# Modulated normalisation, attention and recurrent mixers, and gated feed-forward layers

A Trainium2 kernel in raw Bass, and a series of changes to it. Each change is traced through the code, then its result is given.

The program records instructions into five `Queue` lists, `PE`, `AC`, `DV`, `GP` and `SP`, and replays each list on its engine. A signalled instruction adds one to its queue's semaphore, and `link` also makes an instruction wait for the last signalled one of its own queue. `lin` and `lin_deep` work through weight slabs held as high and low float32r parts in `WR`, and `mm3` adds three products per tile in PSUM, with `bank_free` guarding the reuse of a bank. The generators made by `mod_columns` fill the modulation columns in `MODS` between the slabs of `lin`, reading weights that are fetched into two `place` buffers. `norm` squares `X` into two scratch halves and sums them with a ones matmul, and `barrier()` joins all queues except `SP`.

## The inputs

The reference program's inputs, by name, type and shape:

~~~text
x: float32 [1, 256, 1024]
c: float32 [1, 1024]
ctx: float32 [1, 256, 1024]
c_ctx: float32 [1024]
w_mod: float32 [2, 1024, 9216]
b_mod: float32 [2, 9216]
ffn_in: float32 [2, 2, 1024, 5632]
ffn_out: float32 [2, 2, 2816, 1024]
even_w_in: float32 [1, 1024, 2688]
even_w_out: float32 [1, 1024, 1024]
q_gain: float32 [1, 64]
k_gain: float32 [1, 64]
rwkv_mu: float32 [1, 2, 1920]
rwkv_w0: float32 [1, 2, 512]
rwkv_w2: float32 [1, 2, 64, 512]
rwkv_a0: float32 [1, 2, 512]
rwkv_a2: float32 [1, 2, 64, 512]
rwkv_g2: float32 [1, 128, 512]
rwkv_k_k: float32 [1, 512]
rwkv_k_a: float32 [1, 512]
rwkv_r_k: float32 [1, 8, 64]
rwkv_gn_w: float32 [1, 512]
rwkv_gn_b: float32 [1, 512]
odd_w_in: float32 [1, 1024, 1536]
odd_w_out: float32 [1, 1024, 1024]
sink: float32 [1, 16]
final_gain: float32 [1024]
c_2: float32 [1, 1024]
ctx_2: float32 [1, 256, 1024]
c_ctx_2: float32 [1024]
w_ada_2: float32 [2, 1024, 6144]
b_ada_2: float32 [2, 6144]
g_mix_2: float32 [2, 1024]
g_ffn_2: float32 [2, 1024]
w_in_2: float32 [2, 1024, 6656]
b_gate_2: float32 [2, 3072]
w_a_2: float32 [2, 512, 1024]
lam_2: float32 [2, 4, 64]
subln_g_2: float32 [2, 128]
w_b_2: float32 [2, 512, 1024]
rpb_2: float32 [2, 8, 15, 31]
w_c_2: float32 [2, 512, 1024]
w_out_2: float32 [2, 1024, 1024]
w_up_2: float32 [2, 1024, 5632]
conv_w_2: float32 [2, 3, 5632]
conv_b_2: float32 [2, 5632]
w_down_2: float32 [2, 2816, 1024]
g_final_2: float32 [1024]
~~~

## The kernel

This version passes the check below. Parts that the changes do not touch are left out, as marked.

~~~python
from contextlib import ExitStack
import math
import numpy as np
import concourse.bass as bass
from concourse import mybir
F32 = mybir.dt.float32
F32R = mybir.dt.float32r
ALU = mybir.AluOpType
ACT = mybir.ActivationFunctionType
AXX = mybir.AxisListType.X
P = 128
D = 1024
KD = 8
FF = 2816
KF = 22
NT = 512
EPS = 1e-6
GN_EPS = 64e-5
LAT = (0, 256)
CTX = (256, 512)
EB = math.exp(-0.5)
class Queue:
    def __init__(self, sem):
        self.sem = sem
        self.n = 0
        self.ops = []
        self.past = {}
    def wait(self, toks):
        for t in toks:
            if t is None:
                continue
            if isinstance(t, list):
                self.wait(t)
                continue
            s, v = t
            if self.past.get(id(s), 0) < v:
                self.past[id(s)] = v
                self.ops.append(lambda e, s=s, v=v: e.wait_ge(s, v))
    def put(self, fn, after=(), signal=True):
        self.wait(after)
        if signal:
            self.n += 1
            self.ops.append(lambda e: fn(e).then_inc(self.sem, 1))
            return (self.sem, self.n)
        self.ops.append(fn)
        return None
    def link(self, fn, after=()):
        return self.put(fn, [(self.sem, self.n)] + list(after))
    def now(self):
        return (self.sem, self.n)
    def replay(self, e):
        for f in self.ops:
            f(e)
CST = {}
# ... lines 55 to 62 left out
NCST = _at
NW = 28160
PAIR = 12288
XTRA = 26112
VEC = {}
# ... lines 68 to 76 left out
NVEC = _at
def constants():
    c = np.zeros((P, NCST), np.float32)
    def put(name, a):
        o, w = CST[name]
        a = np.asarray(a, np.float32)
        assert a.shape[1] == w, name
        c[:a.shape[0], o:o + w] = a
# ... lines 85 to 103 left out
    a1 = np.tile(np.repeat(ang, 2, axis=1), (1, 2)).T
# ... lines 105 to 107 left out
    a2 = np.tile(a2, (1, 2)).T
# ... lines 109 to 127 left out
    two = lambda a: np.tile(a, (2, 1))
# ... lines 129 to 137 left out
def program(nc, A, out, dbg=None):
    ctx = ExitStack()
    with ctx:
        def sb(name, shape):
            return ctx.enter_context(nc.sbuf_tensor(name, shape, F32))
        def sem(name):
            return ctx.enter_context(nc.semaphore(name))
        banks = [ctx.enter_context(nc.psum_tensor(f"bank{i}", [P, 512], F32)) for i in range(8)]
        PE, AC, DV, GP, SP = (Queue(sem("s_" + n)) for n in ("pe", "act", "dve", "pool", "sp"))
        X = sb("X", [P, KD, NT])
        with nc.sbuf_tensor("HF", [P, KD, NT], F32) as HF:
            pass
        HH = ctx.enter_context(nc.sbuf_tensor("HH", [P, KD, NT], F32R))
        with nc.sbuf_tensor("H", [P, KD, NT], F32) as H:
            pass
        HL = ctx.enter_context(nc.sbuf_tensor("HL", [P, KD, NT], F32R))
        NS = 3
        ring = [sb(f"ring{i}", [P, 4, 512]) for i in range(NS)]
        with nc.sbuf_tensor("W", [P, NW], F32) as W:
            pass
        WR = ctx.enter_context(nc.sbuf_tensor("WR", [P, NW], F32R))
        cst = sb("cst", [P, NCST])
        vec = sb("vec", [P, NVEC])
        MODS = [sb("MOD0", [P, 72, 2]), sb("MOD1", [P, 72, 2])]
# ... lines 162 to 172 left out
        def C(name, a=0, b=None, p0=0, p1=P):
            o, w = CST[name]
            return cst[p0:p1, o + a:o + (w if b is None else b)]
        def Vc(name, j=0, p0=0, p1=P):
            return vec[p0:p1, VEC[name][0] + j:VEC[name][0] + j + 1]
# ... lines 178 to 186 left out
        def pair(i):
            o = PAIR + 4096 * (plan[i][6] % 2)
            return [WR[:, o + 2048 * j:o + 2048 * j + 2048].rearrange("p (k c) -> p k c", k=4) for j in range(2)]
        def load_ahead():
            while st_["dma"] < len(plan) and plan[st_["dma"]][4] <= st_["raw_epoch"]:
# ... lines 192 to 195 left out
                i = j % NS
                SP.wait([freed.get(j - NS)])
                s_ring_n[i] += 16 * len(plan[j][0])
                for src, k0, c0 in plan[j][0]:
# ... lines 200 to 204 left out
        def split_ahead(upto):
            load_ahead()
            while st_["split"] < len(plan) and plan[st_["split"]][3] <= st_["epoch"]:
# ... lines 208 to 220 left out
                load_ahead()
        def slab(parts, kc, w, kind="split"):
            i = st_["i"]
            st_["i"] += 1
# ... lines 225 to 235 left out
        def done_slab(i, tok):
            if plan[i][5] == "raw":
                freed[i] = tok
            else:
                pair_last[plan[i][6] % 2] = tok
        def release(raw=None):
            st_["epoch"] += 1
            if raw is not None:
                st_["raw_epoch"] += 1
                for i in range(NS):
                    freed[raw - i] = [PE.now(), DV.now(), AC.now()]
        bank_n = [0]
        bank_free = [None] * 8
        busy = set()
        def take():
            while True:
                b = bank_n[0] % 8
                bank_n[0] += 1
                if b not in busy:
                    return b
        def mm(o, l, r, start, stop, after=(), signal=False):
            return PE.put(lambda e: e.matmul(o, l, r, start=start, stop=stop, skip_group_check=True),
                          after, signal)
        def mm3(o, l, r, start, stop, after=(), signal=False):
            mm(o, l[0], r[0], start, False, after)
            mm(o, l[0], r[1], False, False)
            return mm(o, l[1], r[0], False, stop, (), signal)
        def lin(wt, groups, K, rhs, ntok, rhs_ready, consume, bg=None):
            for gi, cols in enumerate(groups):
                bs = [take() for _ in cols]
                busy.update(bs)
                k0 = 0
                while k0 < K:
                    kc = min(4, K - k0)
                    runs = []
                    for m, c in enumerate(cols):
                        if runs and runs[-1][0] + runs[-1][1] == c:
                            runs[-1][1] += P
                        else:
                            runs.append([c, P, m * P])
                    si, ready = slab([(wt[k0 * P:(k0 + kc) * P, c:c + w], 0, o) for c, w, o in runs],
                                     kc, P * len(cols))
                    hi, lo = pair(si)
                    PE.wait([ready])
                    tok = None
                    for m, b in enumerate(bs):
                        if k0 == 0:
                            PE.wait([bank_free[b]])
                        for k in range(kc):
                            last = k0 + k == K - 1
                            sig = last or (m == len(bs) - 1 and k == kc - 1)
                            rh, rl = rhs(k0 + k)
                            t = mm3(banks[b][:, 0:ntok], (hi[:, k, m * P:(m + 1) * P], lo[:, k, m * P:(m + 1) * P]),
                                    (rh[:, 0:ntok], rl[:, 0:ntok]), k0 + k == 0, last,
                                    [rhs_ready[k0 + k]] if rhs_ready else (), sig)
                            if last:
                                sum_squares(1)
                                bank_free[b] = consume(gi, m, banks[b], t)
                                busy.discard(b)
                            if sig:
                                tok = t
                    done_slab(si, tok)
                    k0 += kc
                    if bg:
                        next(bg, None)
                        next(bg, None)
        def lin_tm(wt, c0, width, K, lhs, tiles, lhs_ready, consume):
            bs = [take() for _ in tiles]
            for k0 in range(0, K, 4):
                si, ready = slab([(wt[k0 * P:(k0 + 4) * P, c0:c0 + width], 0, 0)], 4, width)
                hi, lo = pair(si)
                PE.wait([ready])
                for m, b in enumerate(bs):
                    if k0 == 0:
                        PE.wait([bank_free[b]])
                    for k in range(4):
                        last = k0 + k == K - 1
                        sig = last or (m == len(bs) - 1 and k == 3)
                        lh, ll = lhs(k0 + k)
                        cs = slice(tiles[m] * P, (tiles[m] + 1) * P)
                        t = mm3(banks[b][:, 0:width], (lh[:, cs], ll[:, cs]), (hi[:, k, 0:width], lo[:, k, 0:width]),
                                k0 + k == 0, last, [lhs_ready[k0 + k]] if lhs_ready else (), sig)
                        if last:
                            bank_free[b] = consume(m, banks[b], t)
                        if sig:
                            tok = t
                done_slab(si, tok)
        def lin_deep(wt, src, src_ready, ntok, consume):
            bs = [take() for _ in range(8)]
            free = [PE.now()] * 8
            rd = {}
            def part(k):
                q = k % 8
                t = act(HH[:, q, 0:ntok], src[:, k, 0:ntok], ACT.Copy, [src_ready[k], free[q]])
                rd[k] = tt(HL[:, q, 0:ntok], src[:, k, 0:ntok], HH[:, q, 0:ntok].bitcast(F32), ALU.subtract, [t])
            for k in range(4):
                part(k)
            for k0 in range(0, KF, 2):
                si, ready = slab([(wt[(k0 + q) * P:(k0 + q + 1) * P, 512 * h:512 * h + 512], 2 * q + h, 0)
                                  for q in range(2) for h in range(2)], 4, 512)
                for k in (k0 + 4, k0 + 5):
                    if k < KF:
                        part(k)
                hi, lo = pair(si)
                PE.wait([ready])
                for m, b in enumerate(bs):
                    if k0 == 0:
                        PE.wait([bank_free[b]])
                    for q in range(2):
                        k = k0 + q
                        cs = (2 * q + m // 4, slice((m % 4) * P, (m % 4) * P + P))
                        last = k == KF - 1
                        sig = last or (m == 7 and q == 1)
                        t = mm3(banks[b][:, 0:ntok], (hi[:, cs[0], cs[1]], lo[:, cs[0], cs[1]]),
                                (HH[:, k % 8, 0:ntok], HL[:, k % 8, 0:ntok]), k == 0, last, [rd[k]], sig)
                        if last:
                            sum_squares(1, bs[0])
                            bank_free[b] = consume(m, banks[b], t)
                free[k0 % 8] = free[(k0 + 1) % 8] = t
                done_slab(si, t)
        def chunks(c0, n, per=4):
            a = [c0 + P * i for i in range(n)]
            return [a[i:i + per] for i in range(0, n, per)]
        def act(o, i, f, after=(), **kw):
            return AC.link(lambda e: e.activation(o, i, f, **kw), after)
        def tt(o, a, b, op, after=(), q=None):
            return (q or DV).link(lambda e: e.tensor_tensor(o, a, b, op), after)
        def stt(o, a, s, b, op0, op1, after=()):
            return DV.link(lambda e: e.scalar_tensor_tensor(out=o, in0=a, scalar=s, in1=b, op0=op0, op1=op1), after)
        def ts(o, a, s1, s2, op0, op1=None, after=(), q=None):
            if op1 is None:
                return (q or DV).link(lambda e: e.tensor_scalar(o, a, s1, None, op0), after)
            return (q or DV).link(lambda e: e.tensor_scalar(o, a, s1, s2, op0, op1), after)
        def copy(o, a, after=(), q=None):
            return (q or DV).link(lambda e: e.tensor_copy(o, a), after)
        def recip(o, a, after=()):
            return DV.link(lambda e: e.reciprocal(o, a), after)
        def barrier():
            ts_ = [q.now() for q in (PE, AC, DV, GP)]
            for q in (PE, AC, DV, GP):
                q.wait(ts_)
            return ts_
        def debug(name, ap):
            if dbg is None or name not in dbg or st_["planning"]:
                return
            b = barrier()
            o = nc.dram_tensor("dbg_" + name, tuple(ap.shape), F32, kind="ExternalOutput").ap()
            dbg[name] = "dbg_" + name
            SP.wait(b)
            SP.wait([(s_cp[i], cp_n[i]) for i in range(4) if cp_n[i]])
            n_dbg[0] += 16
            SP.ops.append(lambda e: e.dma_start(o, ap).then_inc(s_dbg, 16))
            SP.ops.append(lambda e, v=n_dbg[0]: e.wait_ge(s_dbg, v))
            if all(v for k, v in dbg.items()):
                raise Stop
        n_dbg = [0]
        s_dbg = sem("s_dbg") if dbg is not None else None
        def wv(off, shape):
            n = 1
            for v in shape:
                n *= v
            v = W[:, off:off + n]
            if len(shape) == 2:
                v = v.rearrange("p (a b) -> p a b", a=shape[0])
            elif len(shape) == 3:
                v = v.rearrange("p (a b c) -> p a b c", a=shape[0], b=shape[1])
            return v
        tk_ = {}
        def load(dst, src, s):
            SP.ops.append(lambda e: e.dma_start(dst, src).then_inc(s, 16))
            return (s, 16)
        skew = nc.dram_tensor("skew", (16, 7, 64, 31), F32, kind="Internal").ap()
        t_skew = (s_skew, 256)
        t_vec, t_cst = (s_in[0], 16), (s_in[3], 16)
        def start():
            for q in (PE, AC, DV, GP, SP):
                q.n, q.ops, q.past = 0, [], {}
            st_.update(i=0, epoch=0, split=0, dma=0, raw_epoch=0)
            bank_n[0] = 0
            bank_free[:] = [None] * 8
            freed.clear()
            s_ring_n[:] = [0] * NS
            pair_last[:] = [None] * 2
            cp_n[:] = [0] * 4
            mod_n[:] = [0, 0]
            busy.clear()
            sq_.update(todo=[], k=0, bank=None)
            b_tok2[:] = [None, None]
            load(vec[:, :], A["vec"], s_in[0])
            t_x = load(X[:, :, 0:256], A["x"].rearrange("p (k n) -> p k n", k=KD), s_in[1])
            t_ctx = load(X[:, :, 256:512], A["ctx"].rearrange("p (k n) -> p k n", k=KD), s_in[2])
            load(cst[:, :], A["cst"], s_in[3])
            t_sink = load(bc[:, 0:16], A["sink"].partition_broadcast(P), s_in[4])
            t_lam = load(bc[:, 16:528], A["lam"].partition_broadcast(P), s_in[5])
            ins = [t_vec, t_cst, t_x, t_ctx, t_sink, t_lam]
            AC.wait(ins)
            DV.wait(ins)
            GP.wait(ins)
            PE.wait([t_cst])
        def mod_columns(wt, nmod, bias, src, plan_, MOD):
            steps = nmod * 4
            place = [wv(PAIR + 8192 + 2048 * i, [8, 256]) for i in range(2)]
            acc = [wv(24576 + 512 * i, [2, 256]) for i in range(2)]
            used = [None, None]
            summed = [None, None]
            there = {}
            sums = {}
            def fetch(q):
                if q < steps:
                    GP.wait([used[q % 2]])
                    mod_n[q % 2] += 16
                    GP.ops.append(lambda e: e.dma_start(
                        place[q % 2], wt[:, q * 256:(q + 1) * 256].rearrange("(k p) c -> p k c", p=P))
                        .then_inc(s_mod[q % 2], 16))
                    there[q] = (s_mod[q % 2], mod_n[q % 2])
            fetch(0)
            fetch(1)
            a = act(silc[:, :, :], vec[:, VEC[src][0]:VEC[src][0] + 16].rearrange("p (h k) -> p k h", h=2),
                    ACT.Silu, [t_vec, DV.now(), GP.now()])
            for q in range(steps + 1):
                if q < steps:
                    sums[q] = []
                    for h in range(2):
                        o = acc[q % 2][:, h, :]
                        ts(o, place[q % 2][:, 0, :], silc[:, 0, h:h + 1], None, ALU.mult, None,
                           [there[q], a, summed[q % 2]] + b_tok2)
                        for k in range(1, 8):
                            t = stt(o, place[q % 2][:, k, :], silc[:, k, h:h + 1], o, ALU.mult, ALU.add)
                        sums[q].append(t)
                    used[q % 2] = sums[q]
                    fetch(q + 2)
                if q > 0:
                    c = 2 * (q - 1)
                    b = take()
                    PE.wait([bank_free[b], t_cst] + sums[q - 1])
                    for m in range(2):
                        for h in range(2):
                            t = mm(banks[b][:, 2 * m + h:2 * m + h + 1],
                                   acc[(q - 1) % 2][:, h, m * P:(m + 1) * P], C("ones", 0, 1), True, True, (),
                                   m == 1 and h == 1)
                    summed[(q - 1) % 2] = t
                    o = VEC[bias][0] + c
                    bv = vec[:, o:o + 2].rearrange("p (n o) -> p n o", o=1).to_broadcast([P, 2, 2])
                    t = tt(MOD[:, c:c + 2, :], banks[b][:, 0:4].rearrange("p (n o) -> p n o", o=2), bv,
                           ALU.add, [t])
                    bank_free[b] = t
                    idx = c // 8
                    if c % 8 == 6 and idx in plan_:
                        kind, gain = plan_[idx]
                        m = MOD[:, idx * 8:idx * 8 + 8, :]
                        if kind == "half":
                            ts(m, m, 0.5, None, ALU.mult)
                        else:
                            ts(m, m, 1.0, None, ALU.add)
                            if gain:
                                o = VEC[gain][0]
                                g = vec[:, o:o + 8].rearrange("p (n o) -> p n o", o=1).to_broadcast([P, 8, 2])
                                tt(m, m, g, ALU.mult)
                yield
        def rstd(dst, bank, cols, scale, eps, tok):
            t = ts(dst, bank[:, 0:cols], scale, eps, ALU.mult, ALU.add, [tok])
            free = t
            t = act(dst, dst, ACT.Sqrt, [t])
            return recip(dst, dst, [t]), free
        def square(k, ntok, tok):
            s = wv(24576 + 512 * (k % 2), [512])
            sq_["todo"].append((k, s[:, 0:ntok], act(s[:, 0:ntok], X[:, k, 0:ntok], ACT.Square,
                                                     [tok, b_tok2[k % 2]])))
            sq_["k"] = k + 1
        def sum_squares(lag, b=None):
            while len(sq_["todo"]) > lag:
                k, s, a = sq_["todo"].pop(0)
                if k == 0:
                    sq_["bank"] = take() if b is None else b
                    busy.add(sq_["bank"])
                b = sq_["bank"]
                b_tok2[k % 2] = mm(banks[b][:, 0:s.shape[1]], C("ones"), s, k == 0, k == KD - 1,
                                   [a, bank_free[b], t_cst], True)
        def norm(ntok):
            rs = wv(25600, [512])
            for k in range(sq_["k"], KD):
                square(k, ntok, DV.now())
                sum_squares(1)
            sum_squares(0)
            b = sq_["bank"]
            busy.discard(b)
            sq_["k"] = 0
            t, bank_free[b] = rstd(rs[:, 0:ntok], banks[b], ntok, 1.0 / D, EPS, b_tok2[1])
            return rs, t
        sq_ = {"todo": [], "k": 0, "bank": None}
        b_tok2 = [None, None]
        MOD_ = [MODS[0]]
        def modnorm(ntok, i_shift, i_scale, before=None):
            MOD = MOD_[0]
            pe0 = PE.now()
            rs, t = norm(ntok)
            if before:
                before()
            toks = []
            for k in range(KD):
                t = tt(H[:, k, 0:ntok], X[:, k, 0:ntok], rs[:, 0:ntok], ALU.mult, [pe0, t])
                for h, (a, z) in enumerate((LAT, CTX)):
                    if a < ntok:
                        u = act(H[:, k, a:z], H[:, k, a:z], ACT.Identity, [t],
                                scale=MOD[:, i_scale * 8 + k, h:h + 1], bias=MOD[:, i_shift * 8 + k, h:h + 1])
                u = act(HH[:, k, 0:ntok], H[:, k, 0:ntok], ACT.Copy)
                toks.append(tt(HL[:, k, 0:ntok], H[:, k, 0:ntok], HH[:, k, 0:ntok].bitcast(F32), ALU.subtract, [u]))
            return toks
        def split_h(n, ntok):
            r = []
            for k in range(n):
                u = act(HH[:, k, 0:ntok], H[:, k, 0:ntok], ACT.Copy)
                r.append(tt(HL[:, k, 0:ntok], H[:, k, 0:ntok], HH[:, k, 0:ntok].bitcast(F32), ALU.subtract, [u]))
            return r
        hr = lambda k: (HH[:, k, :], HL[:, k, :])
        def add_scaled(idx, c, bank, tok, ntok):
            MOD = MOD_[0]
            for h, (a, z) in enumerate((LAT, CTX)):
                if a < ntok:
                    t = stt(X[:, c, a:z], bank[:, a:z], MOD[:, idx * 8 + c, h:h + 1], X[:, c, a:z],
                            ALU.mult, ALU.add, [tok])
            square(c, ntok, t)
            return t
        def ffn(w_in, w_out, i0, ntok, bg=None, before=None):
            hk = modnorm(ntok, i0, i0 + 1, before)
            G = wv(0, [KF, 512])
            gt = {}
            sg = [wv(o, [512]) for o in (11264, 11776, XTRA, XTRA + 512)]
            sgf = [None] * 4
            held = {}
            def consume(gi, m, bank, tok):
                if m < 2:
                    i = (2 * gi + m) % 4
                    t = act(sg[i][:, 0:ntok], bank[:, 0:ntok], ACT.Silu, [tok, sgf[i]])
                    held[m] = (i, t)
                    return t
                i, t = held[m - 2]
                j = 2 * gi + m - 2
                t = tt(G[:, j, 0:ntok], sg[i][:, 0:ntok], bank[:, 0:ntok], ALU.mult, [tok, t])
                sgf[i] = t
                gt[j] = t
                return t
            groups = [[g * 256, g * 256 + P, FF + g * 256, FF + g * 256 + P] for g in range(11)]
            lin(w_in, groups, KD, hr, ntok, hk, consume, bg)
            for _ in bg or ():
                pass
            lin_deep(w_out, G, gt, ntok, lambda m, bank, tok: add_scaled(i0 + 2, m, bank, tok, ntok))
            barrier()
        def dcopy(dst, src, after):
            i = cp_i[0] % 4
            cp_i[0] += 1
            GP.wait([(s_cp[i], cp_n[i])] if cp_n[i] else [])
            GP.wait(after)
            cp_n[i] += 16
            GP.ops.append(lambda e: e.dma_start(dst, src).then_inc(s_cp[i], 16))
            return (s_cp[i], cp_n[i])
        def attention(units, base):
            n = len(units)
            Pb = [[wv(base + 1024 * i + 512 * j, [512]) for j in range(2)] for i in range(3)]
            PT = [wv(base + 3072 + 512 * i, [4, 128]) for i in range(2)]
            st = [small[:, 8 * i:8 * i + 8] for i in range(4)]
            S, R = {}, {}
            for i in range(n + 3):
# ... lines 599 to 677 left out
                if 0 <= i - 3 < n:
# ... lines 679 to 682 left out
                    bank_free[b] = copy(u["out"], banks[b][p0:p0 + dv, 0:P], [t])
        def rope(x, rot, cs, sn, after, scr):
            b = take()
            t = mm(banks[b][:, 0:256], C(rot), x, True, True, [bank_free[b]] + after, True)
            t = tt(scr, banks[b][:, 0:256], C(sn), ALU.mult, [t])
            bank_free[b] = t
            tt(x, x, C(cs), ALU.mult)
            return tt(x, x, scr, ALU.add)
        def head_rstd(src, dst, n, width, scale, eps, ready, group):
            t = None
            for m in range(n):
                sq = wv(25088, [512])[:, 0:width]
                t = act(sq, src(m), ACT.Square, [ready, PE.now(), DV.now()])
                b = take()
                t = mm(banks[b][:, 0:width], C(group), sq, True, True, [t, bank_free[b]], True)
                t, bank_free[b] = rstd(dst(m), banks[b], width, scale, eps, t)
            return t
        def even_mixer():
# ... lines 701 to 704 left out
            VT = wv(3584, [4, 128])
            F = wv(4096, [15, 512])
# ... lines 707 to 711 left out
            def keep(dst):
                def f(gi, m, bank, tok):
                    return act(dst(gi, m), bank[:, 0:512], ACT.Copy, [tok])
                return f
# ... lines 716 to 719 left out
            def shift(gi, m, bank, tok):
                j = gi * 4 + m
                t = act(F[:, j, :], bank[:, 0:512], ACT.Identity, [tok, t_om], scale=om[:, j:j + 1])
                f2 = F[:, j, :].rearrange("p (h n) -> p h n", h=2)
                b2 = bank[:, 0:512].rearrange("p (h n) -> p h n", h=2)
                t = stt(f2[:, :, 1:256], b2[:, :, 0:255], Vc("mu0", j), f2[:, :, 1:256], ALU.mult, ALU.add, [t])
                return stt(f2[:, :, 0:255], b2[:, :, 1:256], Vc("mu1", j), f2[:, :, 0:255], ALU.mult, ALU.add, [t])
# ... lines 727 to 730 left out
            RS = wv(16384, [5, 512])
# ... lines 732 to 740 left out
            for kv in range(2):
                for e in range(2):
                    tk.append(dcopy(KDp[kv][64 * e:64 * e + 64, :], K1[64 * kv:64 * kv + 64, :], [t]))
            PE.wait(tk)
            debug("q", Q[:, :, :])
            debug("kd", W[:, 2560:3584])
            units = []
            for h in range(8):
                p0 = 64 * (h % 2)
                kd = KDp[h // 4][p0:p0 + 64, :]
                for qt in range(4):
                    c0, nk = (0, 512) if qt < 2 else (256, 256)
                    units.append(dict(
                        S=[(Q[p0:p0 + 64, h // 2, qt * P:(qt + 1) * P], [(kd[:, c0:c0 + nk], 0)], nk, None, None)],
                        V=[VT[:, c0 // P + c, 64 * (h // 4):64 * (h // 4) + 64] for c in range(nk // P)],
# ... lines 756 to 766 left out
        def rwkv(F, si, t_s2):
            w2s, a2s, g2s = (ring[si % NS][:, q, :] for q in range(3))
            KK = wv(0, [4, 512])
            AA = wv(PAIR, [2, 4, 512])
            LT = wv(PAIR + 4096, [2, 4, 512])
            KDR = wv(PAIR + 8192, [2, 4, 512])
# ... lines 773 to 775 left out
            t1 = act(F[:, 14, :], F[:, 14, :], ACT.Sigmoid)
            PE.wait([t_s2])
            for d in range(2):
                for i in range(4):
# ... lines 780 to 818 left out
            class Tile:
                def __init__(self):
                    self.f = tiles.pop(0)
                    self.v = self.f.rearrange("p (s c) -> p s c", s=8)
                    self.t = [None, None]
                def at(self, s, e):
                    return self.v[64 * e:64 * e + 64, s, :]
                def half(self, d, e):
                    return self.f[64 * e:64 * e + 64, 256 * d:256 * d + 256]
            names = ("D_ts D_st O_ts MS MI al be ka rho pi alt bet kat vt n nt aak n2 n2t "
                     "jd arb ark w1t w2 S U to").split()
            T = {n_: Tile() for n_ in names}
            I = lambda s, e: C("id64", p0=64 * e, p1=64 * e + 64)
            def b4(name):
                return C(name).rearrange("p (o c) -> p o c", o=1).to_broadcast([P, 4, 64])
# ... lines 834 to 842 left out
            T["S"].t = [DV.now(), DV.now()]
            def mm8(d, terms, after):
                bs = [take(), take()]
                after = list(after) + [bank_free[bs[0]], bank_free[bs[1]]]
                for s in range(4):
                    for e in range(2):
                        for q, (l, r) in enumerate(terms):
                            t = mm(banks[bs[e]][64 * e:64 * e + 64, 64 * s:64 * s + 64], l(4 * d + s, e),
                                   r(4 * d + s, e), q == 0, q == len(terms) - 1, after,
                                   s == 3 and e == 1 and q == len(terms) - 1)
                return d, bs, t
            def bank_half(bs, e):
                return banks[bs[e]][64 * e:64 * e + 64, 0:256]
            def ev_copy(dst, res, scale=None, after=()):
                d, bs, t = res
                snap = [t] + list(after)
                if scale is None:
                    a = copy(dst.half(d, 0), bank_half(bs, 0), snap)
                else:
                    a = ts(dst.half(d, 0), bank_half(bs, 0), scale, None, ALU.mult, None, snap)
                b = act(dst.half(d, 1), bank_half(bs, 1), ACT.Copy, snap, scale=1.0 if scale is None else scale)
                bank_free[bs[0]], bank_free[bs[1]] = a, b
                dst.t[d] = [a, b]
            def ev_mask(dst, res, mask, sign):
                d, bs, t = res
                for e in range(2):
                    a = stt(dst.half(d, e), bank_half(bs, e), sign, mask.half(d, e), ALU.mult, ALU.mult,
                            [t, bank_free[bs[e]]])
                    bank_free[bs[e]] = a
                dst.t[d] = [a]
            def ev_add(dst, res, other):
                d, bs, t = res
                for e in range(2):
                    a = tt(dst.half(d, e), bank_half(bs, e), other.half(d, e), ALU.add, [t, other.t[d]])
                    bank_free[bs[e]] = a
                dst.t[d] = [a]
            order = [[256 + 64 * c for c in range(4)] + [64 * c for c in range(4)],
                     [256 + 64 * c for c in (3, 2, 1, 0)] + [64 * c for c in (3, 2, 1, 0)]]
            Y = H[:, 4:8, :]
# ... lines 882 to 884 left out
                def tok(*names):
                    return [T[n_].t[d] for n_ in names]
                def dirv(name):
                    return T[name].f[:, 256 * d:256 * d + 256]
                idb = C("id64").rearrange("p (o c) -> p o c", o=1).to_broadcast([P, 4, 64])
                n, nt, n2, n2t, q, to, U, S = (T[x] for x in ("n", "nt", "n2", "n2t", "jd", "to", "U", "S"))
                def plus_identity():
                    q.t[d] = [tt(q.v[:, sl, :], nt.v[:, sl, :], idb, ALU.add, [nt.t[d], PE.now()])]
# ... lines 893 to 1010 left out
        def odd_mixer():
# ... lines 1012 to 1015 left out
            VT = wv(5120, [4, 256])
# ... lines 1017 to 1032 left out
            for m in range(8):
                t = rope(Q[:, m, :], "rot1", "cos1", "sin1", [t], scr)
            PE.wait(tk + [t])
            units = []
            for h in range(16):
                p0 = 64 * (h % 2)
                kv = h // 4
                for qt in range(2):
                    u = dict(
                        S=[(Q[p0:p0 + 64, h // 2, qt * P:(qt + 1) * P], [(KDp[kv][p0:p0 + 64, P:512], P)], 512,
                            (C("wmask"), P) if qt == 0 else None, bc[:, h:h + 1])],
                        V=[VT[:, c, 64 * kv:64 * kv + 64] for c in range(4)], skip=1,
# ... lines 1045 to 1060 left out
        def mixer2(l):
# ... lines 1062 to 1065 left out
            DB = wv(PAIR + 8192, [4, 512])
            NC = wv(PAIR + 8192, [4, 512])
            Q, K1, VT = wv(8192, [4, 512]), wv(10240, [4, 512]), wv(XTRA, [4, 512])
            BT = wv(PAIR + 4096, [8, 2, 256])
# ... lines 1070 to 1080 left out
            def keep(dst, n, scale=1.0):
                return lambda gi, m, bank, tok: act(dst[:, 4 * gi + m, 0:n], bank[:, 0:n], ACT.Copy, [tok],
                                                    scale=scale)
            def keep_tm(gi_m, bank, tok):
                return copy(VT[:, gi_m, :], bank[:, 0:512], [tok])
            def parts(j, dst, bank, tok):
                u = act(dst[0], bank, ACT.Copy, [tok, PE.now()])
                return tt(dst[1], bank, dst[0].bitcast(F32), ALU.subtract, [u])
            Sh = WR[:, 4096:6144].rearrange("p (k n) -> p k n", k=4)
            Sl = WR[:, 6144:8192].rearrange("p (k n) -> p k n", k=4)
            Y = wv(0, [8, 512])
# ... lines 1092 to 1095 left out
                    def gate(gi, m, bank, tok):
                        return act(sgt[m][:, 0:nq], bank[:, 0:nq], ACT.Sigmoid, [tok, sgf[m]],
                                   bias=Vc(f"bg{l}", 8 * bi + 4 * g + m))
                    def mix(gi, m, bank, tok):
                        y = Y[:, 4 * g + m, 0:nq]
                        if bi == 0:
                            t = tt(y, sgt[m][:, 0:nq], bank[:, 0:nq], ALU.mult, [tok, AC.now()])
                            sgf[m] = t
                            return t
                        f = tt(sgt[m][:, 0:nq], sgt[m][:, 0:nq], bank[:, 0:nq], ALU.mult, [tok, AC.now()])
                        sgf[m] = tt(y, y, sgt[m][:, 0:nq], ALU.add)
                        return f
                    lin(wi, chunks(3584 + 1024 * bi + 512 * g, 4), KD, hr, nq, None, gate)
                    lin(wb, chunks(512 * g, 4), 4, lambda k: (Sh[:, k, :], Sl[:, k, :]), nq, ready, mix)
            U = wv(8192, [4, 512])
# ... lines 1111 to 1114 left out
            for g in range(4):
                for sg_ in range(nq // 256):
                    UC = wv(10240 + 512 * (i % 2), [2, 256])
# ... lines 1118 to 1123 left out
                    b = take()
                    PE.wait([bank_free[b], t])
                    for n_ in range(2):
                        for q, tab in enumerate(("cn", "sn")):
# ... lines 1128 to 1142 left out
            for m in range(4):
                t = rope(Q[:, m, 0:256], "rot2", "cos2", "sin2", [t], scr)
                t = rope(K1[:, m, 0:256], "rot2", "cos2", "sin2", [t], scr)
            PE.wait([t])
            units = []
            for h in range(4):
                for qt in range(nq // P):
                    c0, nk = (0, 512) if qt < 2 else (256, 256)
                    units.append(dict(
                        S=[(Q[64 * m:64 * m + 64, h, qt * P:(qt + 1) * P], [(K1[64 * m:64 * m + 64, h, c0:c0 + nk], 0)],
                            nk, None, None) for m in range(2)],
                        V=[VT[:, c0 // P + c, P * h:P * h + P] for c in range(nk // P)],
# ... lines 1155 to 1172 left out
            for h in range(8):
                for qr in range(4):
                    dst = BT[64 * (qr % 2):64 * (qr % 2) + 64, h, qr // 2, :].rearrange("p (a b) -> p a b", a=4)
                    src = bass.AP(tensor=skew.tensor, offset=((l * 8 + h) * 7 + 3 - qr) * 1984 + 15,
                                  ap=[[30, 64], [1984, 4], [1, 64]])
                    SP.wait([t_skew] + bar)
                    SP.ops.append(lambda e, dst=dst, src=src, h=h: e.dma_start(dst, src).then_inc(s_bt[h], 16))
            units = []
            for h in range(8):
                p0 = 64 * (h % 2)
                for qt in range(nq // P):
                    c0, nk = (0, 512) if qt < 2 else (256, 256)
                    u = dict(
                        S=[(Q[p0:p0 + 64, h // 2, qt * P:(qt + 1) * P], [(K1[p0:p0 + 64, h // 2, c0:c0 + nk], 0)],
                            nk, (BT[:, h, qt, :], 0) if qt < 2 else None, None)],
                        V=[VT[:, c0 // P + c, 64 * h:64 * h + 64] for c in range(nk // P)],
# ... lines 1189 to 1210 left out
        def conv_ffn(l, ntok, bg=None):
            hk = modnorm(ntok, 3, 4)
            G = wv(0, [KF, 512])
# ... lines 1214 to 1218 left out
            def consume(gi, m, bank, tok):
                j = 2 * gi + m if m < 2 else KF + 2 * gi + m - 2
                i = (4 * gi + m) % 6
                o = cv[i][:, 0:ntok]
                t = act(o, bank[:, 0:ntok], ACT.Identity, [tok, cvf[i]], scale=Vc(f"cw{l}1", j), bias=Vc(f"cb{l}", j))
                o2 = o.rearrange("p (h n) -> p h n", h=ns)
                b2 = bank[:, 0:ntok].rearrange("p (h n) -> p h n", h=ns)
                stt(o2[:, :, 1:256], b2[:, :, 0:255], Vc(f"cw{l}0", j), o2[:, :, 1:256], ALU.mult, ALU.add, [t])
                t = stt(o2[:, :, 0:255], b2[:, :, 1:256], Vc(f"cw{l}2", j), o2[:, :, 0:255], ALU.mult, ALU.add)
                if m < 2:
                    ta[m] = (i, act(o, o, ACT.Silu, [t]))
                else:
                    ia, tka = ta[m - 2]
                    g = tt(G[:, j - KF, 0:ntok], cv[ia][:, 0:ntok], o, ALU.mult, [tka])
                    cvf[ia] = cvf[i] = g
                    gt[j - KF] = g
                return t
            groups = [[g * 256, g * 256 + P, FF + g * 256, FF + g * 256 + P] for g in range(11)]
            lin(A["w_up"][l], groups, KD, hr, ntok, hk, consume, bg)
            for _ in bg or ():
                pass
            lin_deep(A["w_down"][l], G, gt, ntok, lambda m, bank, tok: add_scaled(5, m, bank, tok, ntok))
            barrier()
        def gain_norm(dst, gain):
            rs, t = norm(256)
            for k in range(KD):
                stt(dst[:, k, 0:256], X[:, k, 0:256], Vc(gain, k), rs[:, 0:256], ALU.mult, ALU.mult, [t])
            barrier()
        PLAN9 = {1: ("one", None), 4: ("one", None), 7: ("one", None), 2: ("half", None), 8: ("half", None)}
        def body():
            mods = [mod_columns(A["w_mod"][l], 9, f"b_mod{l}", "cc", PLAN9, MODS[l]) for l in range(2)]
            mods += [mod_columns(A["w_ada"][l], 6, f"b_ada{l}", "cc2",
                                 {1: ("one", f"g_mix{l}"), 4: ("one", f"g_ffn{l}")}, MODS[l]) for l in range(2)]
            MOD_[0] = MODS[0]
            def first():
                for _ in range(9):
                    next(mods[0])
            ffn(A["ffn_in"][0, 0], A["ffn_out"][0, 0], 0, NT, mods[0], first)
            for h in range(16):
                rows = A["rpb"][h // 8, h % 8, 4 * 31:11 * 31].rearrange("(r o x) -> r o x", r=7, o=1)
                GP.ops.append(lambda e, h=h, rows=rows: e.dma_start(
                    skew[h], rows.to_broadcast([7, 64, 31])).then_inc(s_skew, 16))
            debug("x1", X[:, :, :])
            even_mixer()
            debug("x2", X[:, :, :])
            ffn(A["ffn_in"][0, 1], A["ffn_out"][0, 1], 6, NT, mods[1])
            debug("x3", X[:, :, :])
            MOD_[0] = MODS[1]
            ffn(A["ffn_in"][1, 0], A["ffn_out"][1, 0], 0, NT)
            debug("x3b", X[:, :, :])
            odd_mixer()
            debug("x4", X[:, :, 0:256])
            ffn(A["ffn_in"][1, 1], A["ffn_out"][1, 1], 6, 256, mods[2])
            gain_norm(X, "fgain")
            debug("x5", X[:, :, 0:256])
            t = dcopy(X[:, :, 256:512], A["ctx2"].rearrange("p (k n) -> p k n", k=KD), barrier())
            AC.wait([t])
            DV.wait([t])
            for l in range(2):
                MOD_[0] = MODS[l]
                mixer2(l)
                debug(f"m{l}", X[:, :, :])
                conv_ffn(l, NT if l == 0 else 256, mods[3] if l == 0 else None)
                debug(f"c{l}", X[:, :, :])
            gain_norm(H, "gfin")
# ... lines 1284 to 1291 left out
        fin = barrier()
        SP.wait(fin)
        SP.wait([t_skew] + [(s_cp[i], cp_n[i]) for i in range(4)])
        if dbg is not None:
            DV.link(lambda e: e.tensor_copy(H[:, :, 0:256], X[:, :, 0:256]))
            SP.wait([DV.now()])
        SP.ops.append(lambda e: e.dma_start(out.rearrange("p (k n) -> p k n", k=KD), H[:, :, 0:256]).then_inc(s_out, 16))
        SP.ops.append(lambda e: e.wait_ge(s_out, 16))
        block = ctx.enter_context(nc.Block())
        @block.sync
        def _(e):
            SP.replay(e)
        @block.tensor
        def _(e):
            PE.replay(e)
        @block.scalar
        def _(e):
            AC.replay(e)
        @block.vector
        def _(e):
            DV.replay(e)
        @block.gpsimd
        def _(e):
            GP.replay(e)
def arrays_of(i):
    f = {k: np.ascontiguousarray(v) for k, v in i.items()}
    def fm(v):
        return v.reshape(-1, P).T
    def xt(v):
        return np.ascontiguousarray(v.T.reshape(KD, P, -1).transpose(1, 0, 2).reshape(P, -1))
# ... lines 1322 to 1351 left out
def kernel(**inputs):
# ... lines 1353 to 1358 left out
    for n, v in a.items():
        feeds[f"in_{n}"] = v
        aps[n] = nc.dram_tensor(f"in_{n}", v.shape, _mybir.dt.from_np(v.dtype), kind="ExternalInput").ap()
    out = nc.dram_tensor("out_0", (P, 2048), _mybir.dt.float32, kind="ExternalOutput").ap()
# ... lines 1363 to 1367 left out
~~~

## The check

Each version is built for the chip and then run in the instruction-level simulator with its race detector on. The run must end, and the outputs must be finite and agree with the reference within bounds. A version can fail by a data race (a PSUM bank conflict among them), a semaphore race, a deadlock, NaN or inf, wrong values, a read of memory that it has not written, or a refusal by the build. The simulator fills memory that was never written with NaN and refuses most reads of bytes that still belong to an earlier tile.

## Change 1, to the kernel above

~~~diff
--- before.py
+++ after.py
@@ -451,46 +451,34 @@
             fetch(0)
             fetch(1)
             a = act(silc[:, :, :], vec[:, VEC[src][0]:VEC[src][0] + 16].rearrange("p (h k) -> p k h", h=2),
-                    ACT.Silu, [t_vec, DV.now(), GP.now()])
-            for q in range(steps + 1):
-                if q < steps:
-                    sums[q] = []
-                    for h in range(2):
-                        o = acc[q % 2][:, h, :]
-                        ts(o, place[q % 2][:, 0, :], silc[:, 0, h:h + 1], None, ALU.mult, None,
-                           [there[q], a, summed[q % 2]] + b_tok2)
-                        for k in range(1, 8):
-                            t = stt(o, place[q % 2][:, k, :], silc[:, k, h:h + 1], o, ALU.mult, ALU.add)
-                        sums[q].append(t)
-                    used[q % 2] = sums[q]
-                    fetch(q + 2)
-                if q > 0:
-                    c = 2 * (q - 1)
-                    b = take()
-                    PE.wait([bank_free[b], t_cst] + sums[q - 1])
-                    for m in range(2):
-                        for h in range(2):
-                            t = mm(banks[b][:, 2 * m + h:2 * m + h + 1],
-                                   acc[(q - 1) % 2][:, h, m * P:(m + 1) * P], C("ones", 0, 1), True, True, (),
-                                   m == 1 and h == 1)
-                    summed[(q - 1) % 2] = t
-                    o = VEC[bias][0] + c
-                    bv = vec[:, o:o + 2].rearrange("p (n o) -> p n o", o=1).to_broadcast([P, 2, 2])
-                    t = tt(MOD[:, c:c + 2, :], banks[b][:, 0:4].rearrange("p (n o) -> p n o", o=2), bv,
-                           ALU.add, [t])
-                    bank_free[b] = t
-                    idx = c // 8
-                    if c % 8 == 6 and idx in plan_:
-                        kind, gain = plan_[idx]
-                        m = MOD[:, idx * 8:idx * 8 + 8, :]
-                        if kind == "half":
-                            ts(m, m, 0.5, None, ALU.mult)
-                        else:
-                            ts(m, m, 1.0, None, ALU.add)
-                            if gain:
-                                o = VEC[gain][0]
-                                g = vec[:, o:o + 8].rearrange("p (n o) -> p n o", o=1).to_broadcast([P, 8, 2])
-                                tt(m, m, g, ALU.mult)
+                    ACT.Silu, [t_vec, PE.now()])
+            PE.wait([t_cst, a])
+            for q in range(steps):
+                b = take()
+                PE.wait([there[q], bank_free[b]])
+                for m in range(2):
+                    for k in range(8):
+                        t = mm(banks[b][:, 2 * m:2 * m + 2], place[q % 2][:, k, m * P:(m + 1) * P],
+                               silc[:, k, :], k == 0, k == 7, (), m == 1 and k == 7)
+                used[q % 2] = t
+                fetch(q + 2)
+                c = 2 * q
+                o = VEC[bias][0] + c
+                bv = vec[:, o:o + 2].rearrange("p (n o) -> p n o", o=1).to_broadcast([P, 2, 2])
+                t = tt(MOD[:, c:c + 2, :], banks[b][:, 0:4].rearrange("p (n o) -> p n o", o=2), bv, ALU.add, [t])
+                bank_free[b] = t
+                idx = c // 8
+                if c % 8 == 6 and idx in plan_:
+                    kind, gain = plan_[idx]
+                    m = MOD[:, idx * 8:idx * 8 + 8, :]
+                    if kind == "half":
+                        ts(m, m, 0.5, None, ALU.mult)
+                    else:
+                        ts(m, m, 1.0, None, ALU.add)
+                        if gain:
+                            o = VEC[gain][0]
+                            g = vec[:, o:o + 8].rearrange("p (n o) -> p n o", o=1).to_broadcast([P, 8, 2])
+                            tt(m, m, g, ALU.mult)
                 yield
         def rstd(dst, bank, cols, scale, eps, tok):
             t = ts(dst, bank[:, 0:cols], scale, eps, ALU.mult, ALU.add, [tok])
~~~

The change computes the modulation columns as PE matmuls of `place` against `silc`, accumulated over eight `k` in PSUM, in place of vector sums reduced by a ones matmul. Two things are to be checked: whether the two accumulation groups in one bank keep their sums when the second starts, and whether `place` and `silc` are rewritten only after the last matmul that reads them.

In each step, `m = 0` puts eight matmuls into columns 0:2 of `banks[b]`, then `m = 1` puts eight into columns 2:4, each with the start flag `k == 0`. The Trainium skill's page on PSUM says that a starting matmul clears the written bits of the whole bank in the quadrants it writes, but not the data. The start of `m = 1` comes after the eighth product of `m = 0`, and nothing is added to columns 0:2 again. Both sums stand until the `tt` on `DV`, which waits for the signal of `m == 1 and k == 7`.

That signal is also `used[q % 2]`, for which `fetch(q + 2)` makes `GP` wait before refilling the buffer. The TensorE page has matmuls complete in program order, so it covers all sixteen reads. Each generator is drained inside its own feed-forward call, whose closing `barrier()` makes `GP` wait for `PE.now()` before a later generator fetches. The `Silu` into `silc` also waits for `PE.now()`, which counts every earlier step's last matmul, and `PE.wait([t_cst, a])` holds the new readers.

Verdict: it passes the check.

Result: the version passed the check.

## Change 2, on top of change 1

~~~diff
--- before.py
+++ after.py
@@ -289,7 +289,6 @@
                                     (rh[:, 0:ntok], rl[:, 0:ntok]), k0 + k == 0, last,
                                     [rhs_ready[k0 + k]] if rhs_ready else (), sig)
                             if last:
-                                sum_squares(1)
                                 bank_free[b] = consume(gi, m, banks[b], t)
                                 busy.discard(b)
                             if sig:
@@ -349,7 +348,6 @@
                         t = mm3(banks[b][:, 0:ntok], (hi[:, cs[0], cs[1]], lo[:, cs[0], cs[1]]),
                                 (HH[:, k % 8, 0:ntok], HL[:, k % 8, 0:ntok]), k == 0, last, [rd[k]], sig)
                         if last:
-                            sum_squares(1, bs[0])
                             bank_free[b] = consume(m, banks[b], t)
                 free[k0 % 8] = free[(k0 + 1) % 8] = t
                 done_slab(si, t)
@@ -419,7 +417,6 @@
             cp_n[:] = [0] * 4
             mod_n[:] = [0, 0]
             busy.clear()
-            sq_.update(todo=[], k=0, bank=None)
             b_tok2[:] = [None, None]
             load(vec[:, :], A["vec"], s_in[0])
             t_x = load(X[:, :, 0:256], A["x"].rearrange("p (k n) -> p k n", k=KD), s_in[1])
@@ -427,19 +424,19 @@
             load(cst[:, :], A["cst"], s_in[3])
             t_sink = load(bc[:, 0:16], A["sink"].partition_broadcast(P), s_in[4])
             t_lam = load(bc[:, 16:528], A["lam"].partition_broadcast(P), s_in[5])
+            for h in range(16):
+                rows = A["rpb"][h // 8, h % 8, 4 * 31:11 * 31].rearrange("(r o x) -> r o x", r=7, o=1)
+                GP.ops.append(lambda e, h=h, rows=rows: e.dma_start(
+                    skew[h], rows.to_broadcast([7, 64, 31])).then_inc(s_skew, 16))
             ins = [t_vec, t_cst, t_x, t_ctx, t_sink, t_lam]
             AC.wait(ins)
             DV.wait(ins)
-            GP.wait(ins)
             PE.wait([t_cst])
         def mod_columns(wt, nmod, bias, src, plan_, MOD):
             steps = nmod * 4
             place = [wv(PAIR + 8192 + 2048 * i, [8, 256]) for i in range(2)]
-            acc = [wv(24576 + 512 * i, [2, 256]) for i in range(2)]
             used = [None, None]
-            summed = [None, None]
             there = {}
-            sums = {}
             def fetch(q):
                 if q < steps:
                     GP.wait([used[q % 2]])
@@ -485,40 +482,25 @@
             free = t
             t = act(dst, dst, ACT.Sqrt, [t])
             return recip(dst, dst, [t]), free
-        def square(k, ntok, tok):
-            s = wv(24576 + 512 * (k % 2), [512])
-            sq_["todo"].append((k, s[:, 0:ntok], act(s[:, 0:ntok], X[:, k, 0:ntok], ACT.Square,
-                                                     [tok, b_tok2[k % 2]])))
-            sq_["k"] = k + 1
-        def sum_squares(lag, b=None):
-            while len(sq_["todo"]) > lag:
-                k, s, a = sq_["todo"].pop(0)
-                if k == 0:
-                    sq_["bank"] = take() if b is None else b
-                    busy.add(sq_["bank"])
-                b = sq_["bank"]
-                b_tok2[k % 2] = mm(banks[b][:, 0:s.shape[1]], C("ones"), s, k == 0, k == KD - 1,
-                                   [a, bank_free[b], t_cst], True)
         def norm(ntok):
+            b = take()
             rs = wv(25600, [512])
-            for k in range(sq_["k"], KD):
-                square(k, ntok, DV.now())
-                sum_squares(1)
-            sum_squares(0)
-            b = sq_["bank"]
-            busy.discard(b)
-            sq_["k"] = 0
-            t, bank_free[b] = rstd(rs[:, 0:ntok], banks[b], ntok, 1.0 / D, EPS, b_tok2[1])
+            xs = X
+            b_tok = None
+            for k in range(KD):
+                s = wv(24576 + 512 * (k % 2), [512])
+                a = act(s[:, 0:ntok], X[:, k, 0:ntok], ACT.Square, [b_tok2[k % 2], DV.now()])
+                b_tok = mm(banks[b][:, 0:ntok], C("ones"), s[:, 0:ntok], k == 0, k == KD - 1,
+                           [a, bank_free[b], t_cst], True)
+                b_tok2[k % 2] = b_tok
+            t, bank_free[b] = rstd(rs[:, 0:ntok], banks[b], ntok, 1.0 / D, EPS, b_tok)
             return rs, t
-        sq_ = {"todo": [], "k": 0, "bank": None}
         b_tok2 = [None, None]
         MOD_ = [MODS[0]]
-        def modnorm(ntok, i_shift, i_scale, before=None):
+        def modnorm(ntok, i_shift, i_scale):
             MOD = MOD_[0]
             pe0 = PE.now()
             rs, t = norm(ntok)
-            if before:
-                before()
             toks = []
             for k in range(KD):
                 t = tt(H[:, k, 0:ntok], X[:, k, 0:ntok], rs[:, 0:ntok], ALU.mult, [pe0, t])
@@ -542,10 +524,9 @@
                 if a < ntok:
                     t = stt(X[:, c, a:z], bank[:, a:z], MOD[:, idx * 8 + c, h:h + 1], X[:, c, a:z],
                             ALU.mult, ALU.add, [tok])
-            square(c, ntok, t)
             return t
-        def ffn(w_in, w_out, i0, ntok, bg=None, before=None):
-            hk = modnorm(ntok, i0, i0 + 1, before)
+        def ffn(w_in, w_out, i0, ntok, bg=None):
+            hk = modnorm(ntok, i0, i0 + 1)
             G = wv(0, [KF, 512])
             gt = {}
             sg = [wv(o, [512]) for o in (11264, 11776, XTRA, XTRA + 512)]
@@ -1238,14 +1219,9 @@
             mods += [mod_columns(A["w_ada"][l], 6, f"b_ada{l}", "cc2",
                                  {1: ("one", f"g_mix{l}"), 4: ("one", f"g_ffn{l}")}, MODS[l]) for l in range(2)]
             MOD_[0] = MODS[0]
-            def first():
-                for _ in range(9):
-                    next(mods[0])
-            ffn(A["ffn_in"][0, 0], A["ffn_out"][0, 0], 0, NT, mods[0], first)
-            for h in range(16):
-                rows = A["rpb"][h // 8, h % 8, 4 * 31:11 * 31].rearrange("(r o x) -> r o x", r=7, o=1)
-                GP.ops.append(lambda e, h=h, rows=rows: e.dma_start(
-                    skew[h], rows.to_broadcast([7, 64, 31])).then_inc(s_skew, 16))
+            for _ in range(12):
+                next(mods[0])
+            ffn(A["ffn_in"][0, 0], A["ffn_out"][0, 0], 0, NT, mods[0])
             debug("x1", X[:, :, :])
             even_mixer()
             debug("x2", X[:, :, :])
~~~

The change computes all squares inside `norm`, runs twelve modulation steps before the first `ffn`, moves the `skew` copies into `start`, and drops `GP.wait(ins)`. Two things are to be checked: whether each square in `norm` follows the last write of its `X` slice and the last read of its scratch half, and whether everything on `GP` is ordered after the input loads it depends on.

Each of the eight squares in `norm` waits for `b_tok2[k % 2]` and `DV.now()`. `add_scaled` and `gain_norm` write `X` through `link` on `DV`, where every instruction waits for the one before it, so that count covers all of them. The DMA writes of `X` are held by `AC.wait(ins)` and, for `ctx2`, by `AC.wait([t])`. The matmul that reads half `k % 2` signals and becomes `b_tok2[k % 2]`: square 2 waits for matmul 0, and the next `norm` starts from matmuls 6 and 7. `head_rstd` also uses 25088 to 25600, but `rstd` makes `DV` wait for its matmul, so `DV.now()` covers that reader.

In `start`, `GP` receives sixteen copies from `A["rpb"]` to `skew`, both in DRAM, and 16 × 16 = 256 is the value in `t_skew`. `mod_columns` gives `GP` only weight fetches into `place`. None of these touches a tile that `ins` loads. The `barrier()` closing the first `ffn` makes `GP` wait for `AC.now()` and `DV.now()`, and both queues open with waits on `ins`.

Verdict: it passes the check.

Result: the version passed the check.

## Change 3, on top of change 1

~~~diff
--- before.py
+++ after.py
@@ -289,7 +289,6 @@
                                     (rh[:, 0:ntok], rl[:, 0:ntok]), k0 + k == 0, last,
                                     [rhs_ready[k0 + k]] if rhs_ready else (), sig)
                             if last:
-                                sum_squares(1)
                                 bank_free[b] = consume(gi, m, banks[b], t)
                                 busy.discard(b)
                             if sig:
@@ -349,7 +348,6 @@
                         t = mm3(banks[b][:, 0:ntok], (hi[:, cs[0], cs[1]], lo[:, cs[0], cs[1]]),
                                 (HH[:, k % 8, 0:ntok], HL[:, k % 8, 0:ntok]), k == 0, last, [rd[k]], sig)
                         if last:
-                            sum_squares(1, bs[0])
                             bank_free[b] = consume(m, banks[b], t)
                 free[k0 % 8] = free[(k0 + 1) % 8] = t
                 done_slab(si, t)
@@ -517,8 +515,6 @@
             MOD = MOD_[0]
             pe0 = PE.now()
             rs, t = norm(ntok)
-            if before:
-                before()
             toks = []
             for k in range(KD):
                 t = tt(H[:, k, 0:ntok], X[:, k, 0:ntok], rs[:, 0:ntok], ALU.mult, [pe0, t])
~~~

The change removes the `sum_squares` calls from `lin` and `lin_deep`, and the call of `before` from `modnorm`. Two things are to be checked: whether the columns of `MOD` that the first `modnorm` uses as scale and bias are written before it reads them, and whether each scratch half filled by `square` is summed before a later `square` overwrites it.

`body` passes `first` through `ffn` to `modnorm` as `before`, and no line of `modnorm` calls it now. `mods[0]` is a generator, so its body runs only at a `next`, and the earliest one left is in `lin`, which `ffn` enters after `modnorm` has returned. With `i0` at 0, the first `ACT.Identity` activation reads column 8 of `MODS[0]` as scale and column 0 as bias. Neither `start` nor the head of `body` writes them. The writer, `tt(MOD[:, c:c + 2, :]`, stands on `DV` behind eight `HL` subtractions, each waiting for an `AC` copy that follows these activations. The read therefore always comes before any write, and it takes bytes of `MOD0` that nothing has filled.

The scratch halves hold in this first `norm`, which keeps its own `sum_squares(1)`: square 2 waits for matmul 0. In `lin_deep`, though, eight squares now enter two halves with no ones matmul between them, so square 2 overwrites square 0 unsummed. That second fault lies behind the first `modnorm`, so the unwritten modulation columns are met first.

Verdict: it reads memory that it has not written, or goes out of bounds.

Result: the version read memory that it had not written, or went out of bounds.

~~~text
RuntimeError: Attempt to read data for sbuf tensor MOD0 (id: 18) accessed memory that's uninitialized
~~~
